# Squared-ReLU path of the MLP up blocks: quadrant shift folded into the ScalarE squares, followed by full-width VectorE transposes

A Trainium2 kernel in raw Bass, reviewed for correctness before it was run.

## The reference

~~~python
import math
import jax, jax.numpy as jnp
from jax import lax
import numpy as np
D_MODEL = 2048
BATCH = 1
SEQ = 256
DEPTH = 2
CHUNK = 64
EPS = 1e-6
RET_HEADS = 8
RET_DK = 128
RET_DV = 128
RET_QK_WIDTH = RET_HEADS * RET_DK
RET_WIDTH = RET_HEADS * RET_DV
LRU_WIDTH = D_MODEL // 2
LRU_BLOCKS = 8
LRU_BW = LRU_WIDTH // LRU_BLOCKS
CONV_WIDTH = 4
LRU_C = 8.0
HYB_IN = 2 * RET_QK_WIDTH + 2 * RET_WIDTH + 2 * LRU_WIDTH
HYB_OUT = RET_WIDTH + LRU_WIDTH
ROPE_BASE = 10000.0
ATT_HEADS = 32
ATT_KV = 4
ATT_GROUP = ATT_HEADS // ATT_KV
ATT_HD = 64
ATT_QKV = (ATT_HEADS + 2 * ATT_KV) * ATT_HD
WINDOW = 128
WIN_CHUNKS = WINDOW // CHUNK
FF = 4 * D_MODEL
N_EVEN = (DEPTH + 1) // 2
N_ODD = DEPTH // 2
kernel_name = 'hybrid_retention_rglru_swa_sink_trunk'
def rmsnorm(x, w):
    xf = x.astype(jnp.float32)
    y = xf * lax.rsqrt(jnp.mean(xf * xf, axis=-1, keepdims=True) + EPS)
    return (y * w.astype(jnp.float32)).astype(x.dtype)
def rotary(x, pos):
    half = x.shape[-1] // 2
    freqs = ROPE_BASE ** (-jnp.arange(half, dtype=jnp.float32) / half)
    ang = pos[:, None] * freqs[None, :]
    cos = jnp.cos(ang)[None, :, None, :]
    sin = jnp.sin(ang)[None, :, None, :]
    x1, x2 = x[..., :half], x[..., half:]
    return jnp.concatenate([x1 * cos - x2 * sin, x1 * sin + x2 * cos], axis=-1)
def retention(q, k, v):
    B, S, H, dk = q.shape
    dv = v.shape[-1]
    N = S // CHUNK
    log_g = jnp.log1p(-jnp.power(2.0, -5.0 - jnp.arange(H, dtype=jnp.float32)))
    j = jnp.arange(CHUNK, dtype=jnp.float32)
    dmat = jnp.exp(log_g[:, None, None] * jnp.abs(j[:, None] - j[None, :]))
    qc = q.reshape(B, N, CHUNK, H, dk)
    kc = k.reshape(B, N, CHUNK, H, dk)
    vc = v.reshape(B, N, CHUNK, H, dv)
    s_intra = jnp.einsum('bnjhd,bnlhd->bnhjl', qc, kc) * dmat[None, None]
    intra = jnp.einsum('bnhjl,bnlhe->bnjhe', s_intra, vc)
    k_dec = kc * jnp.exp(log_g[None, :] * (CHUNK - 1 - j)[:, None])[:, :, None]
    kv = jnp.einsum('bnlhd,bnlhe->nbhde', k_dec, vc)
    chunk_decay = jnp.exp(log_g * CHUNK)[None, :, None, None]
    def step(state, kv_i):
        return chunk_decay * state + kv_i, state
    _, s_before = lax.scan(step, jnp.zeros_like(kv[0]), kv)
    q_dec = qc * jnp.exp(log_g[None, :] * (j + 1.0)[:, None])[:, :, None]
    inter = jnp.einsum('bnjhd,nbhde->bnjhe', q_dec, s_before)
    return (intra + inter).reshape(B, S, H, dv)
def lru_combine(e1, e2):
    a1, b1 = e1
    a2, b2 = e2
    return a1 * a2, a2 * b1 + b2
def rg_lru_block(xb, gate, conv_w, conv_b, w_a, b_a, w_x, b_x, lam):
    B, S, W = xb.shape
    xf = xb.astype(jnp.float32)
    xp = jnp.pad(xf, ((0, 0), (CONV_WIDTH - 1, 0), (0, 0)))
    xc = conv_b.astype(jnp.float32) + xp[:, 0:S] * conv_w[0]
    for tap in range(1, CONV_WIDTH):
        xc = xc + xp[:, tap:tap + S] * conv_w[tap]
    xblk = xc.reshape(B, S, LRU_BLOCKS, LRU_BW)
    r = jax.nn.sigmoid(jnp.einsum('bsnc,ncd->bsnd', xblk, w_a.astype(jnp.float32)).reshape(B, S, W) + b_a)
    i = jax.nn.sigmoid(jnp.einsum('bsnc,ncd->bsnd', xblk, w_x.astype(jnp.float32)).reshape(B, S, W) + b_x)
    log_a = -LRU_C * r * jax.nn.softplus(-lam.astype(jnp.float32))
    a = jnp.exp(log_a)
    mult = jnp.sqrt(-jnp.expm1(2.0 * log_a))
    mult = jnp.where(jnp.arange(S)[None, :, None] == 0, 1.0, mult)
    b = mult * i * xc
    _, h = lax.associative_scan(lru_combine, (a, b), axis=1)
    return h * jax.nn.gelu(gate.astype(jnp.float32), approximate=True)
def hybrid_mixer(h, w_in, ret_norm_w, conv_w, conv_b, w_a, b_a, w_x, b_x, lam, w_out, pos):
    B, S, _ = h.shape
    proj = h @ w_in
    cuts = [RET_QK_WIDTH, 2 * RET_QK_WIDTH, 2 * RET_QK_WIDTH + RET_WIDTH,
            2 * RET_QK_WIDTH + 2 * RET_WIDTH, 2 * RET_QK_WIDTH + 2 * RET_WIDTH + LRU_WIDTH]
    q, k, v, g, xb, gate = jnp.split(proj, cuts, axis=-1)
    q = rotary(q.reshape(B, S, RET_HEADS, RET_DK).astype(jnp.float32), pos) * (RET_DK ** -0.5)
    k = rotary(k.reshape(B, S, RET_HEADS, RET_DK).astype(jnp.float32), pos)
    v = v.reshape(B, S, RET_HEADS, RET_DV).astype(jnp.float32)
    o = retention(q, k, v)
    o = o * lax.rsqrt(jnp.mean(o * o, axis=-1, keepdims=True) + EPS)
    o = o.reshape(B, S, RET_WIDTH) * ret_norm_w.astype(jnp.float32)
    ret_out = o * jax.nn.silu(g.astype(jnp.float32))
    lru_out = rg_lru_block(xb, gate, conv_w, conv_b, w_a, b_a, w_x, b_x, lam)
    merged = jnp.concatenate([ret_out, lru_out], axis=-1).astype(h.dtype)
    return merged @ w_out
def shift_chunks(t, s):
    if s == 0:
        return t
    n = t.shape[1]
    pad = [(0, 0)] * t.ndim
    pad[1] = (s, 0)
    return jnp.pad(t, pad)[:, :n]
def swa_sink_attention(h, w_qkv, sinks, w_out):
    B, S, _ = h.shape
    N = S // CHUNK
    qkv = h @ w_qkv
    q, k, v = jnp.split(qkv, [ATT_HEADS * ATT_HD, (ATT_HEADS + ATT_KV) * ATT_HD], axis=-1)
    q = q.reshape(B, N, CHUNK, ATT_KV, ATT_GROUP, ATT_HD)
    k = k.reshape(B, N, CHUNK, ATT_KV, ATT_HD)
    v = v.reshape(B, N, CHUNK, ATT_KV, ATT_HD)
    backs = list(range(WIN_CHUNKS - 1, -1, -1))
    keys = jnp.concatenate([shift_chunks(k, s) for s in backs], axis=2)
    vals = jnp.concatenate([shift_chunks(v, s) for s in backs], axis=2)
    key_back = (WIN_CHUNKS - 1) - jnp.arange(WIN_CHUNKS * CHUNK) // CHUNK
    valid = jnp.arange(N)[:, None] >= key_back[None, :]
    scores = jnp.einsum('bnqkgd,bnskd->bnkgqs', q, keys).astype(jnp.float32) * (ATT_HD ** -0.5)
    scores = jnp.where(valid[None, :, None, None, None, :], scores, -1e30)
    sink = sinks.astype(jnp.float32).reshape(ATT_KV, ATT_GROUP)[None, None, :, :, None, None]
    m = jnp.maximum(jnp.max(scores, axis=-1, keepdims=True), sink)
    p = jnp.exp(scores - m)
    probs = p / (jnp.sum(p, axis=-1, keepdims=True) + jnp.exp(sink - m))
    out = jnp.einsum('bnkgqs,bnskd->bnqkgd', probs.astype(vals.dtype), vals)
    return out.reshape(B, S, ATT_HEADS * ATT_HD) @ w_out
def sqrelu_mlp(h, w_up, w_down):
    u = jax.nn.relu(h @ w_up)
    return (u * u) @ w_down
def setup_inputs(seed: int = 0) -> dict:
    key = jax.random.key(seed)
    ks = jax.random.split(key, 20)
    f32 = jnp.float32
    nrm = lambda k, shape, scale: jax.random.normal(k, shape, f32) * scale
    u = jax.random.uniform(ks[10], (N_EVEN, LRU_WIDTH), f32, 0.9, 0.999)
    a0 = u ** (1.0 / LRU_C)
    lam = jnp.log(a0) - jnp.log1p(-a0)
    return {
        'x': nrm(ks[0], (BATCH, SEQ, D_MODEL), 1.0),
        'norm_mix_w': 1.0 + nrm(ks[1], (DEPTH, D_MODEL), 0.02),
        'norm_mlp_w': 1.0 + nrm(ks[2], (DEPTH, D_MODEL), 0.02),
        'final_norm_w': 1.0 + nrm(ks[3], (D_MODEL,), 0.02),
        'hyb_w_in': nrm(ks[4], (N_EVEN, D_MODEL, HYB_IN), D_MODEL ** -0.5),
        'ret_norm_w': 1.0 + nrm(ks[5], (N_EVEN, RET_WIDTH), 0.02),
        'lru_conv_w': nrm(ks[6], (N_EVEN, CONV_WIDTH, LRU_WIDTH), CONV_WIDTH ** -0.5),
        'lru_conv_b': nrm(ks[7], (N_EVEN, LRU_WIDTH), 0.01),
        'lru_w_a': nrm(ks[8], (N_EVEN, LRU_BLOCKS, LRU_BW, LRU_BW), LRU_BW ** -0.5),
        'lru_b_a': nrm(ks[9], (N_EVEN, LRU_WIDTH), 0.01),
        'lru_w_x': nrm(ks[11], (N_EVEN, LRU_BLOCKS, LRU_BW, LRU_BW), LRU_BW ** -0.5),
        'lru_b_x': nrm(ks[12], (N_EVEN, LRU_WIDTH), 0.01),
        'lru_lambda': lam,
        'hyb_w_out': nrm(ks[13], (N_EVEN, HYB_OUT, D_MODEL), HYB_OUT ** -0.5),
        'attn_w_qkv': nrm(ks[14], (N_ODD, D_MODEL, ATT_QKV), D_MODEL ** -0.5),
        'attn_sinks': nrm(ks[15], (N_ODD, ATT_HEADS), 0.5),
        'attn_w_out': nrm(ks[16], (N_ODD, ATT_HEADS * ATT_HD, D_MODEL), (ATT_HEADS * ATT_HD) ** -0.5),
        'mlp_w_up': nrm(ks[17], (DEPTH, D_MODEL, FF), D_MODEL ** -0.5),
        'mlp_w_down': nrm(ks[18], (DEPTH, FF, D_MODEL), FF ** -0.5),
    }
def reference(x, norm_mix_w, norm_mlp_w, final_norm_w, hyb_w_in, ret_norm_w, lru_conv_w,
              lru_conv_b, lru_w_a, lru_b_a, lru_w_x, lru_b_x, lru_lambda, hyb_w_out,
              attn_w_qkv, attn_sinks, attn_w_out, mlp_w_up, mlp_w_down):
    pos = jnp.arange(x.shape[1], dtype=jnp.float32)
    for layer in range(DEPTH):
        h = rmsnorm(x, norm_mix_w[layer])
        if layer % 2 == 0:
            e = layer // 2
            y = hybrid_mixer(h, hyb_w_in[e], ret_norm_w[e], lru_conv_w[e], lru_conv_b[e],
                             lru_w_a[e], lru_b_a[e], lru_w_x[e], lru_b_x[e], lru_lambda[e],
                             hyb_w_out[e], pos)
        else:
            o = layer // 2
            y = swa_sink_attention(h, attn_w_qkv[o], attn_sinks[o], attn_w_out[o])
        x = x + y.astype(x.dtype)
        h = rmsnorm(x, norm_mlp_w[layer])
        x = x + sqrelu_mlp(h, mlp_w_up[layer], mlp_w_down[layer]).astype(x.dtype)
    return rmsnorm(x, final_norm_w)
_drawn_inputs = setup_inputs
def setup_inputs(seed=0):
    import zlib
    import numpy as np
    out = dict(_drawn_inputs(seed))
    spreads = {}
    factors = {'norm_mix_w': 2.779,
     'final_norm_w': 8.704,
     'ret_norm_w': 6.304,
     'lru_conv_b': 3.024,
     'lru_b_a': 64.0,
     'lru_b_x': 64.0,
     'attn_sinks': 64.0,
     'norm_mlp_w': 8.0}
    for name, (base, spread) in spreads.items():
        noise = np.random.default_rng([zlib.crc32(name.encode()), seed]).standard_normal(out[name].shape)
        drawn = base * np.exp(spread * noise) if base else spread * noise
        out[name] = __import__('jax').numpy.asarray(drawn.astype(out[name].dtype))
    for name, factor in factors.items():
        out[name] = (out[name] * factor).astype(out[name].dtype)
    return out
~~~

## The kernel before

This version passed the check below.

Parts that the change does not touch are left out, as marked.

~~~python
from contextlib import ExitStack
import numpy as np
import concourse.bass as bass
from concourse import mybir
from concourse.alu_op_type import AluOpType as ALU
ACT = mybir.ActivationFunctionType
F32 = mybir.dt.float32
F32R = mybir.dt.float32r
AX_X = mybir.AxisListType.X
P = 128
QUAD = 32
QUADRANTS = P // QUAD
D_MODEL = 2048
SEQ = 256
TT = SEQ // P
KT = D_MODEL // P
NB = 512
COLS = D_MODEL // NB
FF = 4 * D_MODEL
CHUNKS = FF // D_MODEL
CHUNK = 64
EPS = 1e-6
RET_HEADS = 8
RET_DK = 128
HG = NB // RET_DK
LRU_BLOCKS = 8
LG = LRU_BLOCKS // 2
TAPS = 4
LRU_C = 8.0
GELU_2C = 2.0 * float(np.sqrt(2.0 / np.pi))
HD = 64
GROUP = 8
KV = 4
PAIRS = GROUP // 2
SCALE = HD ** -0.5
MASKED = -1e30
DECAY_W = SEQ + P
UNITS = 4
HALVES = 8
RING = 4
AHEAD = 4
MIX_IN = [("xb", 0), ("gate", 0), ("q", 0), ("k", 0), ("v", 0), ("g", 0),
          ("xb", 1), ("gate", 1), ("q", 1), ("k", 1), ("v", 1), ("g", 1)]
MIX_COL = {"q": 0, "k": 2, "v": 4, "g": 6, "xb": 8, "gate": 10}
RESIDUAL = [("res", j) for j in range(COLS)]
def mlp_blocks(last_kind):
    blocks = []
    for c in range(CHUNKS):
        blocks += [("up", j) for j in range(COLS)]
        blocks += [(last_kind if c == CHUNKS - 1 else "down", j) for j in range(COLS)]
    return blocks
BLOCKS = (MIX_IN + RESIDUAL + mlp_blocks("res")
          + [("kv", 0)] + [("aq", g) for g in range(KV)] + RESIDUAL + mlp_blocks("fin"))
NBLK = len(BLOCKS)
MIX_OUT0 = len(MIX_IN)
MLP0 = MIX_OUT0 + COLS
QKV0 = MLP0 + 2 * CHUNKS * COLS
ATT_OUT0 = QKV0 + 1 + KV
MLP1 = ATT_OUT0 + COLS
PERIOD = 2 * COLS
NORM_OF = [0] * MIX_OUT0 + [None] * COLS + [1] * 32 + [2] * (1 + KV) + [None] * COLS + [3] * 32
BY_ACT = {"xb", "gate", "q", "k", "v", "g", "kv", "aq", "up"}
TURNED = {"xb", "gate", "q", "k", "g", "kv", "aq", "up", "res"}
DIRECT = {"xb", "kv", "aq"}
BY_QUADRANT = {"up", "res"} | DIRECT
SPLIT = {"g", "up", "res"}
PLAIN = TURNED - SPLIT - DIRECT
FROM_STAGE = {"gate"}
TURN_AT = {"q": 4, "k": 4, "g": 4, "gate": 2}
QUADRANTS_AT = {kind: {1: 4, 2: 6, 3: 6} for kind in BY_QUADRANT}
QUADRANTS_AT["aq"] = {0: 16}
QUADRANTS_EARLY = {1: 6, 2: 10}
QUADRANTS_PAIR = {6: 4, 7: 4, 8: 4, 9: 4}
STATIONARY_STARTS = ({MIX_OUT0, MLP0, QKV0, ATT_OUT0, MLP1}
                     | {m + PERIOD * c + COLS for m in (MLP0, MLP1) for c in range(CHUNKS)})
PAIR_CHUNKS = CHUNKS - 1
PAIRS0 = {m + PERIOD * c + COLS + 2 * n for m in (MLP0, MLP1) for c in range(PAIR_CHUNKS) for n in range(2)}
PAIRS1 = {b + 1 for b in PAIRS0}
FIRST_PAIRS = {m + PERIOD * c + COLS for m in (MLP0, MLP1) for c in range(PAIR_CHUNKS)}
PAIR_STEPS = [("P", 1), ("L", 2), ("P", 5), ("L", 3), ("P", 2), ("P", 6), ("P", 4), ("L", 4), ("P", 7),
              ("L", 5), ("P", 3), ("R", 2), ("R", 3), ("R", 4), ("R", 5), ("R", 6), ("R", 7), (None, 0),
              ("L", 6), ("L", 7)]
PAIR_SPLIT = 17
STEP_OF = {what: k for k, what in enumerate(PAIR_STEPS)}
PAIR_UNITS = [("L", 0), ("R", 0), ("L", 1), ("L", 2), ("R", 1), ("R", 2), ("R", 3), ("L", 3)]
PAIR_FREE = [STEP_OF["P", 4] + 1, STEP_OF["P", 3] + 1, STEP_OF["L", 3] + 1, STEP_OF["L", 5] + 1,
             STEP_OF["R", 3] + 1, STEP_OF["R", 5] + 1, STEP_OF["R", 7] + 1, STEP_OF["L", 7] + 1]
PIECE_OF = {1: (0, 0), 5: (0, 0), 6: (0, 0), 2: (0, 1), 4: (0, 1), 7: (1, 0), 3: (1, 1)}
SUM_AFTER = {STEP_OF["P", 1]: 5, STEP_OF["L", 2]: 7, STEP_OF["P", 5]: 6, STEP_OF["P", 2]: 4}
SUM_COUNT = {5: 1, 7: 2, 6: 3, 4: 4}
LAST_TURNED_AT = STEP_OF["R", 6]
WOVEN = ({MIX_OUT0, QKV0, ATT_OUT0}
         | {m + COLS * n for m in (MLP0, MLP1) for n in range(2 * CHUNKS)}) - PAIRS0
NSTEP = [PAIR_SPLIT if b in PAIRS0 else len(PAIR_STEPS) - PAIR_SPLIT if b in PAIRS1 else HALVES
         for b in range(NBLK)]
STEP0 = [sum(NSTEP[:b]) for b in range(NBLK + 1)]
def ring(b, k):
    return (STEP0[b] + k) % RING
# ... lines 99 to 120 left out
WOVEN_ORDER = ([(0, k) for k in range(6)] + [(1, 0), (1, 1), (0, 6), (0, 7)]
               + [(1, k) for k in range(2, 8)])
ATT_ORDER = ([(0, k) for k in range(6)] + [(1, k) for k in range(4)] + [(0, 6), (0, 7)]
             + [(1, k) for k in range(4, 8)])
def piece(b, k):
# ... lines 126 to 129 left out
    return b, k
def late(b):
    if b in (ATT_OUT0, ATT_OUT0 + 1):
        return 4 if b == ATT_OUT0 else 1
    if b + 1 in FIRST_PAIRS:
        return 1
    return 2 if b in WOVEN else 0
LRU_IN_SLOT = {2: 0, 3: 1, 4: 2, 5: 3, 8: 4, 9: 5, 10: 6, 11: 7}
LRU_BEFORE = {2: 4, 4: 6, 5: 8}
CONV_AT = [2, 1, 1, 2]
def lru_steps(b, k):
    return [(LRU_IN_SLOT[b - d], d * HALVES + k) for d in (1, 0) if b - d in LRU_IN_SLOT]
ATT_AT = {"scores": 3, "max": 3, "exp": 4, "turn": 7, "value": 8, "out": 9, "low": 8}
def att_steps(b, k):
    return [(BLOCKS[b - 1 - d][1], d * HALVES + k) for d in (1, 0)
            if QKV0 < b - 1 - d < ATT_OUT0]
def quadrants_at(kind, b):
    if b + 1 in FIRST_PAIRS:
        return QUADRANTS_PAIR
    return QUADRANTS_EARLY if b == ATT_OUT0 else QUADRANTS_AT[kind]
def total(kinds, each):
    out = [0]
    for kind, _ in BLOCKS:
        out.append(out[-1] + (each if kind in kinds else 0))
    return out
INIT_HALVES = 2 * COLS
X_TURN_AT = {2: 2, 4: 3}
ZEROS_GROUPS = 2
PIECED = 4
SUMS_AT = {1: 0, 2: 1, 4: 2, 5: 3}
N_EVAC_ACT = total(BY_ACT, TT)
N_EVAC_DVE = total({"res", "down", "fin"}, TT)
N_TURNED = total(TURNED, 2)
N_MOVED = total(TURNED - DIRECT, 2)
N_SPLIT = total(SPLIT, 2)
def out_at(kind, b):
    return (max(quadrants_at(kind, b)) if kind in BY_QUADRANT else TURN_AT[kind]) + 1 + late(b)
N_SQUARED = total({"up"}, TT)
N_SUMS = total({"res", "fin"}, TT)
SUMMED_FIRST = N_SUMS[NBLK - 1] + TT * COLS
class Slot:
    def __init__(self, b, i=None):
        self.b, self.i = b, i
    def plus(self, start, per):
        return start if self.i is None else self.i * per + start
    def halves(self, n):
        per = STEP0[self.b + PERIOD] - STEP0[self.b] if self.i is not None else 0
        return self.plus(STEP0[self.b] + n, per)
    def pairs(self, per, n, b=None):
        return self.plus(per * sum(p < (self.b if b is None else b) for p in PAIRS0) + n, 2 * per)
    def chunks(self, per, n):
        return self.plus(per * sum(p + 1 < self.b for p in FIRST_PAIRS) + n, per)
    def count(self, table, at, more=0):
        x = self.b + at
        per = table[x + PERIOD] - table[x] if self.i is not None else 0
        return self.plus(table[x] + more, per)
def run_slots(engine, body):
# ... lines 187 to 211 left out
def build(nc, t):
    ctx = ExitStack()
    with ctx:
        def sb(name, shape, dt=F32):
            return ctx.enter_context(nc.sbuf_tensor(name, shape, dt))
        def sem(name):
            return ctx.enter_context(nc.semaphore(name))
# ... lines 219 to 241 left out
        AREA = 10764
        area = sb("area", [P, AREA])
        place = {"at": 0}
        def take(*shape):
            n = int(np.prod(shape))
            at = place["at"]
            place["at"] = at + n
            assert place["at"] <= AREA, (place["at"], AREA)
            v = area[:, at:at + n]
            if len(shape) == 2:
                v = v.rearrange("p (a b) -> p a b", a=shape[0])
            if len(shape) == 3:
                v = v.rearrange("p (a b c) -> p a b c", a=shape[0], b=shape[1])
            return v
        decay = take(HG, DECAY_W)
        gate_w = take(2, LG, P)
        xb_t = take(LG, TAPS - 1 + SEQ)
        gate_t = take(LG, SEQ)
        q_t = take(HG, SEQ)
        k_t = take(HG, SEQ)
        o_tok = take(TT, NB)
        v_tok = o_tok
        p_ret = take(2, DECAY_W)
        xc = take(SEQ)
        ri = take(2, SEQ)
        a_lru = take(SEQ)
        th = take(SEQ)
        h_lru = take(SEQ)
        gel, gel2 = junk[:, 0:SEQ], junk[:, SEQ:2 * SEQ]
        ret_ms = take(TT * HG)
        ret_inv = take(TT * HG)
        sig_g = q_t.rearrange("p a b -> p (a b)").rearrange("p (t n) -> p t n", t=TT)
        rot_tmp = o_tok
        place["at"] = 0
        kk_t = take(KV, SEQ)
        qq_t = take(PAIRS, SEQ)
        v_att = take(TT, KV * HD)
        v_even = take(2, KV * HD)
        probs = take(TT, GROUP, P)
        probs_t = take(TT, GROUP, P)
        sink = take(KV, GROUP)
        mx = take(TT, GROUP)
        neg_m = take(TT, GROUP)
        den = take(TT, GROUP)
        den_s = take(TT, GROUP)
        den_i = take(TT, GROUP)
        final_w = take(D_MODEL)
        s_sum = take(4, 2, P)
        acc = ctx.enter_context(nc.psum_tensor("acc", [P, 2, TT, NB], F32))
        bank = ctx.enter_context(nc.psum_tensor("bank", [P, 4, NB], F32))
# ... lines 292 to 376 left out
        V_NORM = [0, KT, 2 * KT, 3 * KT]
        V_RET, V_CONV = 4 * KT, 4 * KT + 8
        V_CB, V_BA, V_BX, V_LAM = V_CONV + 32, V_CONV + 40, V_CONV + 48, V_CONV + 56
# ... lines 380 to 493 left out
        def _(pool):
# ... lines 495 to 500 left out
            for name, r0, n in (("ret_norm_w", 0, 8), ("lru_conv_w", 8, 32), ("lru_conv_b", 40, 8),
                                ("lru_b_a", 48, 8), ("lru_b_x", 56, 8), ("lru_lambda", 64, 8)):
                src = t[name][0]
                src = src.rearrange("w (k p) -> (w k) p", p=P) if name == "lru_conv_w" else \
                    src.rearrange("(k p) -> k p", p=P)
                pool.dma_start(vec_rows[r0:r0 + n, 1, :], src).then_inc(vecs_loaded, 16)
            pool.dma_start(rope[:, :, :], t["rope"].rearrange("(t p) d -> p t d", p=P)).then_inc(rope_loaded, 16)
            def load_gate_w(half):
# ... lines 509 to 522 left out
            for n in range(LRU_BLOCKS):
                if n == LG:
# ... lines 525 to 527 left out
                    load_decay(1)
                pool.wait_ge(turned_out, INIT_HALVES + N_TURNED[1 + 6 * (n // LG) + 1])
                if n > 0:
                    pool.wait_ge(lru_done, n)
# ... lines 532 to 536 left out
                nc.gpsimd.tensor_tensor(gel2[:, :], gel[:, :], g, ALU.mult).then_inc(gelu_done, 1)
            pool.wait_ge(turned_out, INIT_HALVES + N_TURNED[MIX_OUT0])
            pool.dma_start(sink.rearrange("p g h -> p (g h)"), t["attn_sinks"][0].partition_broadcast(P)
                           ).then_inc(late_loaded, 16)
            pool.dma_start(final_w[:, :], t["final_norm_w"].partition_broadcast(P)).then_inc(final_loaded, 16)
        @block.scalar
        def _(act):
# ... lines 544 to 561 left out
            def turned_parts(hi, kt, scale, n_turned, n_banks, by_quadrant=False):
                act.wait_ge(turned, n_turned)
                src = (turn if by_quadrant else bank)[:, n_banks, :].rearrange("p (k s) -> p k s", k=2)
                if scale is None:
                    nc.scalar.activation(hi[:, kt:kt + 2, :], src, ACT.Copy).then_inc(turned_hi, 1)
                else:
                    nc.scalar.activation(hi[:, kt, :], src[:, 0, :], ACT.Copy, scale=vec(scale))
                    nc.scalar.activation(hi[:, kt + 1, :], src[:, 1, :], ACT.Copy,
                                         scale=vec(scale + 1)).then_inc(turned_hi, 1)
            def square_sums(norm, j):
                for tt in range(TT):
                    if (norm, j, tt) == (0, 0, 0):
                        act.wait_ge(zeros_done, ZEROS_GROUPS)
                    else:
                        act.wait_ge(summed, TT * (COLS * norm + j) + tt)
                    nc.scalar.activation(junk[:, :], x[:, tt, j * NB:(j + 1) * NB], ACT.Square,
                                         accum_out=sums[:, norm, tt, j:j + 1]).then_inc(summed, 1)
            def root(norm):
                act.wait_ge(ms_ready, norm + 1)
                nc.scalar.activation(rms[:, norm, :], ms[:, norm, :], ACT.Sqrt).then_inc(rms_ready, 1)
            def leave(slot, kind, j):
                b = slot.b - 1
                act.wait_ge(half_used, slot.halves(late(b)))
                if b > 0 and BLOCKS[b - 1][0] in DIRECT:
                    act.wait_ge(turned_out, slot.count(N_TURNED, -1, INIT_HALVES))
                norm = NORM_OF[b]
                act.wait_ge(rinv_ready, norm + 1)
                for tt in range(TT):
                    src = acc[:, b % 2, tt, :]
                    s = rinv[:, norm, tt:tt + 1]
                    if kind == "g":
                        nc.scalar.activation(sig_g[:, tt, :], src, ACT.Sigmoid, scale=s).then_inc(sig_g_done, 1)
                    if kind == "v":
                        ins = nc.scalar.activation(v_tok[:, tt, :], src, ACT.Copy, scale=s)
                    elif kind == "kv":
                        nc.scalar.activation(v_att[:, tt, :], src[:, KV * HD:], ACT.Copy, scale=s)
                        ins = nc.scalar.activation(
                            stage[:, tt, :].rearrange("p (g two d) -> p g two d", g=KV, two=2),
                            src[:, 0:KV * HD].rearrange("p (g d) -> p g d", g=KV).unsqueeze(2)
                            .broadcast_to([P, KV, 2, HD]), ACT.Copy, scale=s)
                    else:
                        ins = nc.scalar.activation(stage[:, tt, :], src, ACT.Relu if kind == "up" else ACT.Copy, scale=s)
                    ins.then_inc(evac_act, 1)
                if kind == "up":
                    for tt in range(TT):
                        act.wait_ge(evac_act, slot.count(N_EVAC_ACT, -1, tt + 1))
                        nc.scalar.activation(stage[:, tt, :], stage[:, tt, :], ACT.Square).then_inc(squared, 1)
            def lru(n, step):
                if step == 5:
                    act.wait_ge(gates_done, n + 1)
                    act.wait_ge(soft_ready, 1)
                    for m, col in enumerate((V_BA, V_BX)):
                        nc.scalar.activation(ri[:, m, :], bank[:, 3, m * SEQ:(m + 1) * SEQ], ACT.Sigmoid,
                                             bias=vec(col + n)).then_inc(sig_done, 1)
                    act.wait_ge(poly_done, n + 1)
                    nc.scalar.activation(gel[:, :], gel2[:, :], ACT.Sigmoid, scale=GELU_2C).then_inc(gelsig_done, 1)
                if step == 6:
                    act.wait_ge(sig_done, 2 * n + 1)
                    nc.scalar.activation(a_lru[:, :], ri[:, 0, :], ACT.Exp,
# ... lines 621 to 637 left out
            def attention(g, k):
                if g == 0 and k == 1:
                    nc.scalar.activation(soft[:, 0, 0:1], soft[:, 1, 0:1], ACT.Exp)
                for tt in range(TT) if k == ATT_AT["exp"] else ():
# ... lines 642 to 647 left out
                    nc.scalar.activation(den_s[:, tt, :], den_s[:, tt, :], ACT.Exp).then_inc(exp_done, 1)
                for tt in range(TT) if k == ATT_AT["turn"] else ():
                    act.wait_ge(probs_turned, TT * g + tt + 1)
                    nc.scalar.activation(probs_t[:, tt],
# ... lines 652 to 658 left out
            def tokens(slot):
                act.wait_ge(tokens_added, slot.chunks(4, 4))
                nc.scalar.activation(s_hi[:, :, :, :], s_sum[:, :, :, :], ACT.Copy).then_inc(tokens_hi, 1)
            def post(slot, k):
                b = slot.b - 1
                if b < 0:
                    return
                kind, j = BLOCKS[b]
                if b - 1 + COLS in FIRST_PAIRS and k == 6:
                    tokens(slot)
                if k == late(b) and kind in BY_ACT:
                    leave(slot, kind, j)
                if k == 1 + late(b) and kind in ("res", "fin"):
                    act.wait_ge(evac_dve, slot.count(N_EVAC_DVE, 0))
                    square_sums(next_norm(b), j)
                if kind in SPLIT and k == out_at(kind, b):
                    hi, _, kt, scale = target(b)
                    for m in range(2):
                        turned_parts(hi, kt + 2 * m, None if scale is None else scale + 2 * m,
                                     slot.count(N_MOVED, -1, INIT_HALVES + m + 1), m, kind in BY_QUADRANT)
                if k == 4 and kind == "res" and j == COLS - 1:
                    root(next_norm(b))
            act.dma_start(ident[:, :], t["ident"]).then_inc(ident_loaded, 16)
            act.dma_start(vec_rows[0:KT, 0, :],
                          t["norm_mix_w"][0].rearrange("(k p) -> k p", p=P)).then_inc(norm0_loaded, 16)
            act.wait_ge(zeroed, 1)
            nc.scalar.activation(soft[:, 0, 0:TAPS - 1], xb_t[:, 0, 0:TAPS - 1], ACT.Square).then_inc(table_loaded, 1)
            act.wait_ge(vecs_ready, 1)
            act.wait_ge(table_loaded, 1)
            def x_parts(j):
                for m in range(2):
                    turned_parts(a_hi, COLS * j + 2 * m, COLS * j + 2 * m, 2 * j + m + 1, 2 * (j % 2) + m)
            def first_half(h):
                for e in range(2):
                    act.wait_ge((x_turned, turned)[e], h + 1)
                    nc.scalar.activation(a_hi[:, 2 * h + e, :], x_part(h, e), ACT.Copy,
                                         scale=vec(2 * h + e)).then_inc((x_hi, turned_hi)[e], 1)
# ... lines 696 to 752 left out
        def _(dve):
# ... lines 754 to 806 left out
            def turned_parts(hi, lo, kt, scale, n_split, n_banks, by_quadrant=False):
                dve.wait_ge(turned_hi, n_split)
                src = (turn if by_quadrant else bank)[:, n_banks, :].rearrange("p (k s) -> p k s", k=2)
                if scale is None:
                    nc.vector.tensor_tensor(lo[:, kt:kt + 2, :], src, hi[:, kt:kt + 2, :].bitcast(F32),
                                            ALU.subtract).then_inc(turned_out, 1)
                else:
                    for e in range(2):
                        ins = nc.vector.scalar_tensor_tensor(
                            lo[:, kt + e, :], src[:, e, :], vec(scale + e), hi[:, kt + e, :].bitcast(F32),
                            ALU.mult, ALU.subtract)
                    ins.then_inc(turned_out, 1)
            def mean_square(norm, n_sums):
                dve.wait_ge(summed, n_sums)
# ... lines 821 to 847 left out
            def softplus():
                lam = vecs[:, V_LAM:V_LAM + LRU_BLOCKS]
                ab, z, nl, s, s2, p, neg8, pos4 = (soft[:, i, :] for i in range(8))
                link(nc.vector.tensor_scalar(nl, lam, -1.0, None, ALU.mult))
                nc.vector.tensor_tensor(ab, lam, nl, ALU.max).then_inc(soft_abs, 1)
                dve.wait_ge(soft_exp, 1)
                link(nc.vector.tensor_scalar(s, z, 2.0, None, ALU.add))
# ... lines 855 to 865 left out
            def lru(n, step):
# ... lines 867 to 877 left out
                if step == 6:
                    dve.wait_ge(th_done, n + 1)
                    nc.vector.tensor_scalar(th[:, :], th[:, :], 2.0 ** -116, None, ALU.max).then_inc(th_safe, 1)
                if step == 8:
                    dve.wait_ge(sig_done, 2 * n + 2)
# ... lines 883 to 916 left out
            def attention(g, k):
# ... lines 918 to 929 left out
                if k == ATT_AT["low"]:
# ... lines 931 to 934 left out
                    low_part(1)
                for tt in range(TT) if k == ATT_AT["max"] else ():
                    n = TT * g + tt
                    dve.wait_ge(scores_done, n + 1)
                    dve.wait_ge(late_loaded, 16)
                    link(nc.vector.tensor_reduce(mx[:, tt, :], scores(tt), AX_X, ALU.max))
                    by_e = sink[:, g, :].rearrange("p (q e) -> p e q", e=2)
                    m = mx[:, tt, :].rearrange("p (e q) -> p e q", e=2)
                    link(nc.vector.scalar_tensor_tensor(m, m, SCALE, by_e, ALU.mult, ALU.max))
                    nc.vector.tensor_tensor(den_s[:, tt, :].rearrange("p (e q) -> p e q", e=2), by_e, m, ALU.subtract)
                    nc.vector.tensor_scalar(neg_m[:, tt, :], mx[:, tt, :], -1.0, None,
# ... lines 946 to 948 left out
                    dve.wait_ge(exp_done, n + 1)
                    link(nc.vector.tensor_tensor(den_i[:, tt, :], den[:, tt, :], den_s[:, tt, :], ALU.add))
                    link(nc.vector.reciprocal(den_i[:, tt, :], den_i[:, tt, :]))
                    nc.vector.tensor_tensor(probs[:, tt], probs[:, tt],
                                            den_i[:, tt, :].unsqueeze(2).broadcast_to([P, GROUP, P]),
                                            ALU.mult).then_inc(probs_ready, 1)
            def turn_quadrants(slot, k, kind, j):
                at = {tick + late(slot.b - 1): n for tick, n in quadrants_at(kind, slot.b - 1).items()}
                if k not in at:
                    return
                if k == min(at):
                    dve.wait_ge(turned_out, slot.count(N_TURNED, -1, INIT_HALVES))
                if k == min(at) and kind == "up":
                    dve.wait_ge(squared, slot.count(N_SQUARED, 0))
                if k == min(at) and kind == "res":
                    dve.wait_ge(evac_dve, slot.count(N_EVAC_DVE, 0))
                if k == min(at) and kind in DIRECT:
                    dve.wait_ge(evac_act, slot.count(N_EVAC_ACT, 0))
                src = x[:, :, j * NB:(j + 1) * NB] if kind == "res" else stage
                src = src.rearrange("p t (k f c) -> p t k f c", k=COLS, f=QUADRANTS)
                if kind in DIRECT:
                    tile = {"xb": xb_t[:, :, TAPS - 1:], "kv": kk_t, "aq": qq_t}[kind]
                    dst = tile.rearrange("p k (t a c) -> p t k a c", t=TT, a=QUADRANTS)
                else:
                    dst = turn.rearrange("p m (k t a c) -> p t (m k) a c", k=2, t=TT, a=QUADRANTS)
                done = sum(n for tick, n in at.items() if tick < k)
                for n in range(done, done + at[k]):
                    a, f = divmod(n, QUADRANTS)
                    ins = nc.vector.transpose(dst[f * QUAD:(f + 1) * QUAD, :, :, a, :],
                                              src[a * QUAD:(a + 1) * QUAD, :, :, f, :])
                if k == max(at):
                    ins.then_inc(turned_out if kind in DIRECT else turned, 2)
            def plain_target(kind, j):
                tile = {"gate": gate_t, "q": q_t, "k": k_t}[kind]
                return lambda m: tile[:, 2 * m:2 * m + 2, :]
            def post(slot, k):
                b = slot.b - 1
                if b < 0:
                    return
                kind, j = BLOCKS[b]
                if k == late(b) and kind in ("res", "down", "fin"):
                    dve.wait_ge(half_used, slot.halves(late(b)))
                    for tt in range(TT):
                        c = BLOCKS[b + (b in PAIRS0) - (b in PAIRS1)][1]
                        xs = x[:, tt, c * NB:(c + 1) * NB]
                        nc.vector.tensor_tensor(xs, xs, accumulator(b, tt), ALU.add).then_inc(evac_dve, 1)
                if k == 1 + late(b):
                    if kind in "qk":
                        dve.wait_ge(rope_loaded, 16)
                        dve.wait_ge(evac_act, slot.count(N_EVAC_ACT, 0))
                        rotate()
                    if kind == "g":
                        for tt in range(TT):
                            dve.wait_ge(evac_act, slot.count(N_EVAC_ACT, -1, tt + 1))
                            link(nc.vector.tensor_tensor(turn[:, tt, :], stage[:, tt, :], sig_g[:, tt, :], ALU.mult))
                            nc.vector.tensor_tensor(turn[:, tt, :], turn[:, tt, :], o_tok[:, tt, :],
                                                    ALU.mult).then_inc(gated, 1)
                    if kind == "kv":
                        dve.wait_ge(evac_act, slot.count(N_EVAC_ACT, 0))
                        nc.vector.memset(v_even[0:CHUNK, 0, :], 0.0)
                        nc.vector.tensor_copy(v_even[CHUNK:P, 0, :], v_att[0:CHUNK, 0, :])
                        nc.vector.tensor_copy(v_even[0:CHUNK, 1, :], v_att[CHUNK:P, 0, :])
                        nc.vector.tensor_copy(v_even[CHUNK:P, 1, :], v_att[0:CHUNK, 1, :]).then_inc(values_ready, 1)
                if kind in BY_QUADRANT:
                    turn_quadrants(slot, k, kind, j)
                if kind in TURNED and k == out_at(kind, b):
                    for m in range(2):
                        if kind in SPLIT:
                            hi, lo, kt, scale = target(b)
                            turned_parts(hi, lo, kt + 2 * m, None if scale is None else scale + 2 * m,
                                         slot.count(N_SPLIT, -1, INIT_HALVES + m + 1), m, kind in BY_QUADRANT)
                        elif kind in PLAIN:
                            dve.wait_ge(turned, slot.count(N_MOVED, -1, INIT_HALVES + m + 1))
                            nc.vector.tensor_copy(plain_target(kind, j)(m),
                                                  bank[:, m, :].rearrange("p (k s) -> p k s", k=2)
                                                  ).then_inc(turned_out, 1)
                if slot.b in PAIRS0:
                    add_part(slot, k)
                if b + COLS in FIRST_PAIRS and k == out_at(kind, b):
                    add_tokens(slot)
                if b + COLS in FIRST_PAIRS and k == HALVES - 1:
                    dve.wait_ge(tokens_added, slot.chunks(4, 4))
                if b - 1 + COLS in FIRST_PAIRS and k == 7:
                    tokens_rest(slot)
                if k == 3 + late(b) and kind == "fin" and j < COLS - 1:
                    weigh(j)
                if k == 3 and kind == "res" and j == COLS - 1:
                    mean_square(next_norm(b), slot.count(N_SUMS, 0, TT * COLS))
                if k == 5 and kind == "res" and j == COLS - 1:
                    inverse(next_norm(b))
            nc.vector.memset(junk[:, :], 0.0).then_inc(junk_zeroed, 1)
# ... lines 1040 to 1045 left out
            def first_half(h):
                for e in range(2):
                    dve.wait_ge((x_hi, turned_hi)[e], h + 1)
                    kt = 2 * h + e
                    nc.vector.scalar_tensor_tensor(
                        a_lo[:, kt, :], x_part(h, e), vec(kt), a_hi[:, kt, :].bitcast(F32),
                        ALU.mult, ALU.subtract).then_inc((x_lo, turned_out)[e], 1)
                    dve.wait_ge((hi_first, hi_ready)[e], h + 1)
                    nc.vector.tensor_tensor(w_lo[:, h, e, :], raw[:, h // 2, 2 * (h % 2) + e, :],
# ... lines 1055 to 1093 left out
            for tt in range(TT):
# ... lines 1095 to 1098 left out
                if tt < TT - 1:
                    nc.vector.tensor_tensor(xs, xs, done, ALU.add).then_inc(evac_dve, 1)
                else:
                    left, right = slice(0, NB // 2), slice(NB // 2, NB)
                    nc.vector.tensor_tensor(xs[:, left], xs[:, left], done[:, left], ALU.add).then_inc(evac_dve, 1)
                    link(nc.vector.tensor_tensor(xs[:, right], xs[:, right], done[:, right], ALU.add))
                    dve.wait_ge(tile_done, tt + 2)
# ... lines 1106 to 1119 left out
        def _(pe):
# ... lines 1121 to 1165 left out
            def turn_x(h):
# ... lines 1167 to 1169 left out
                if h == 3:
                    pe.wait_ge(turned_out, 2)
                for e in range(2):
                    for tt in range(TT):
                        c = (2 * h + e) * P
                        ins = nc.tensor.transpose(x_part(h, e)[:, tt * P:(tt + 1) * P], x[:, tt, c:c + P],
                                                  ident[:, :])
                    ins.then_inc((x_turned, turned)[e], 1)
            def first_products(h):
                for e in range(2):
# ... lines 1180 to 1183 left out
                    for tt in range(TT):
                        a, xh = acc[:, 0, tt, :], a_hi[:, kt, tt * P:(tt + 1) * P]
                        nc.tensor.matmul(a, xh, wh, start=kt == 0, stop=False)
                    pe.wait_ge((x_lo, turned_out)[e], h + 1)
                    for tt in range(TT):
                        a, xl = acc[:, 0, tt, :], a_lo[:, kt, tt * P:(tt + 1) * P]
# ... lines 1190 to 1211 left out
            def last_products(slot):
                b = slot.b
                for tt in range(TT):
# ... lines 1215 to 1229 left out
                    if tt < TT - 1:
                        ins.then_inc(tile_done, 1)
            def turn_block(src, banks, parts=(0, 1)):
                for m in parts:
                    for e in range(2):
                        for tt in range(TT):
                            c = (2 * m + e) * P
                            ins = nc.tensor.transpose(
                                bank[:, banks + m, e * SEQ + tt * P:e * SEQ + (tt + 1) * P],
                                src[:, tt, c:c + P], ident[:, :])
                    ins.then_inc(turned, 1)
            def post(slot):
                b = slot.b - 1
                kind, j = BLOCKS[b]
                if kind not in TURNED - BY_QUADRANT:
                    return
                if kind in FROM_STAGE:
                    pe.wait_ge(evac_act, slot.count(N_EVAC_ACT, 0))
                    src = stage
                elif kind in "qk":
                    pe.wait_ge(rotated, {("q", 0): 1, ("k", 0): 2, ("q", 1): 3, ("k", 1): 4}[(kind, j)])
                    src = turn
                else:
                    pe.wait_ge(gated, TT * (j + 1))
                    pe.wait_ge(ret_evac, TT * (j + 1))
                    src = turn
                pe.wait_ge(turned_out, slot.count(N_TURNED, -1, INIT_HALVES))
                turn_block(src, 0)
            def lru_gates(n):
                pe.wait_ge(conv_done, n + 1)
# ... lines 1260 to 1267 left out
            def ret_score(half, h):
                if h == 0:
                    pe.wait_ge(turned_out, INIT_HALVES + N_TURNED[4 + 6 * half])
                    pe.wait_ge(sig_done, 2 * (LG * (half + 1) - 1))
                if h >= 2:
# ... lines 1273 to 1277 left out
            def ret_value(half, h):
                if h == 0:
                    pe.wait_ge(evac_act, N_EVAC_ACT[5 + 6 * half])
                pe.wait_ge(ret_decayed, HG * half + h + 1)
                p = p_ret[:, h % 2, :]
# ... lines 1283 to 1293 left out
            def att_scores(g, tt):
                if tt == 0:
                    pe.wait_ge(masked, g + 1)
                    if g > 0:
                        pe.wait_ge(att_lo, TT * g)
                    pe.wait_ge(turned_out, INIT_HALVES + N_TURNED[QKV0 + 2 + g])
                for q in range(PAIRS):
                    for e in range(2):
# ... lines 1302 to 1345 left out
            def body(slot):
                b = slot.b
                if b >= 2:
                    if BLOCKS[b - 2][0] in BY_ACT:
                        pe.wait_ge(evac_act, slot.count(N_EVAC_ACT, -1))
                    else:
                        pe.wait_ge(evac_dve, slot.count(N_EVAC_DVE, -1))
                if b in STATIONARY_STARTS:
                    pe.wait_ge(turned_out, slot.count(N_TURNED, -1, INIT_HALVES))
                for k in range(NSTEP[b]):
                    what = pair_step(b, k)
# ... lines 1357 to 1361 left out
                    if b in FIRST_PAIRS and k == LAST_TURNED_AT:
                        pe.wait_ge(turned_out, slot.count(N_TURNED, 0, INIT_HALVES))
                    if what == ("R", 2):
                        pe.wait_ge(part_added, slot.pairs(4, 4))
                    if b == 0 and k >= PIECED:
                        pe.wait_ge(turned_out, k + 1)
                    if b == MIX_OUT0 and k in LRU_BEFORE:
                        pe.wait_ge(lru_lo, LRU_BEFORE[k])
# ... lines 1370 to 1373 left out
                    if b in WOVEN and k == HALVES - 2:
                        if BLOCKS[b - 1][0] in BY_ACT:
                            pe.wait_ge(evac_act, slot.count(N_EVAC_ACT, 0))
                        else:
                            pe.wait_ge(evac_dve, slot.count(N_EVAC_DVE, 0))
                    if b - 1 in STATIONARY_STARTS and k == 0:
                        pe.wait_ge(turned_out, slot.count(N_TURNED, -1, INIT_HALVES))
                    if b == 0 and k < PIECED:
                        first_products(k)
# ... lines 1383 to 1386 left out
                    if b == 0 and k == 5:
                        pe.wait_ge(vecs_loaded, 144)
                        pe.wait_ge(turned_out, INIT_HALVES)
                        nc.tensor.transpose(bank[:, 2, 0:4 * KT], vec_rows[0:4 * KT, 0, :], ident[0:4 * KT, 0:4 * KT])
                        nc.tensor.transpose(bank[:, 2, 4 * KT:136], vec_rows[0:72, 1, :],
                                            ident[0:72, 0:72]).then_inc(vecs_turned, 1)
                    if b == 0 and k in X_TURN_AT:
                        j = X_TURN_AT[k]
                        pe.wait_ge(x_loaded[j], 16)
                        pe.wait_ge(turned_out, 2 * (j - 1))
                        turn_block(x[:, :, j * NB:(j + 1) * NB], 2 * (j % 2))
                    if b > 0:
# ... lines 1399 to 1409 left out
_INS = ["x", "norm_mix_w", "norm_mlp_w", "final_norm_w", "hyb_w_in", "ret_norm_w", "lru_conv_w", "lru_conv_b",
        "lru_w_a", "lru_b_a", "lru_w_x", "lru_b_x", "lru_lambda", "hyb_w_out", "attn_w_qkv", "attn_sinks",
        "attn_w_out", "mlp_w_up", "mlp_w_down"]
def kernel(**inputs):
# ... lines 1414 to 1419 left out
    for name, a in given.items():
        arrays[f"in_{name}"] = a
        tensors[name] = nc.dram_tensor(f"in_{name}", a.shape, mybir.dt.from_np(a.dtype), kind="ExternalInput").ap()
    tensors["out"] = nc.dram_tensor("out_y", (1, SEQ, D_MODEL), F32, kind="ExternalOutput").ap()
# ... lines 1424 to 1427 left out
~~~

## The change

The change takes load off the Vector engine in the MLP up blocks. ScalarE used to square `stage` in place, and VectorE then did sixteen 32-partition transposes that also moved data between quadrants. Now ScalarE squares from `stage` into a new buffer `shifted`, placing each 32-partition piece in its target quadrant, spread over several ticks. VectorE then needs only four 128-partition block transposes into `turn`.

~~~diff
--- before.py
+++ after.py
@@ -61,17 +61,19 @@
 NORM_OF = [0] * MIX_OUT0 + [None] * COLS + [1] * 32 + [2] * (1 + KV) + [None] * COLS + [3] * 32
 BY_ACT = {"xb", "gate", "q", "k", "v", "g", "kv", "aq", "up"}
 TURNED = {"xb", "gate", "q", "k", "g", "kv", "aq", "up", "res"}
 DIRECT = {"xb", "kv", "aq"}
-BY_QUADRANT = {"up", "res"} | DIRECT
+BY_QUADRANT = {"res"} | DIRECT
+BY_VECTOR = BY_QUADRANT | {"up"}
 SPLIT = {"g", "up", "res"}
 PLAIN = TURNED - SPLIT - DIRECT
 FROM_STAGE = {"gate"}
 TURN_AT = {"q": 4, "k": 4, "g": 4, "gate": 2}
 QUADRANTS_AT = {kind: {1: 4, 2: 6, 3: 6} for kind in BY_QUADRANT}
 QUADRANTS_AT["aq"] = {0: 16}
 QUADRANTS_EARLY = {1: 6, 2: 10}
-QUADRANTS_PAIR = {6: 4, 7: 4, 8: 4, 9: 4}
+SQUARES_AT = {0: 4, 1: 6, 2: 6}
+SQUARES_PAIR = {2: 2, 3: 2, 4: 2, 5: 2, 6: 2, 7: 2, 8: 2, 9: 2}
 STATIONARY_STARTS = ({MIX_OUT0, MLP0, QKV0, ATT_OUT0, MLP1}
                      | {m + PERIOD * c + COLS for m in (MLP0, MLP1) for c in range(CHUNKS)})
 PAIR_CHUNKS = CHUNKS - 1
 PAIRS0 = {m + PERIOD * c + COLS + 2 * n for m in (MLP0, MLP1) for c in range(PAIR_CHUNKS) for n in range(2)}
@@ -142,11 +144,11 @@
 ATT_AT = {"scores": 3, "max": 3, "exp": 4, "turn": 7, "value": 8, "out": 9, "low": 8}
 def att_steps(b, k):
     return [(BLOCKS[b - 1 - d][1], d * HALVES + k) for d in (1, 0)
             if QKV0 < b - 1 - d < ATT_OUT0]
+def squares_at(b):
+    return SQUARES_PAIR if b + 1 in FIRST_PAIRS else SQUARES_AT
 def quadrants_at(kind, b):
-    if b + 1 in FIRST_PAIRS:
-        return QUADRANTS_PAIR
     return QUADRANTS_EARLY if b == ATT_OUT0 else QUADRANTS_AT[kind]
 def total(kinds, each):
     out = [0]
     for kind, _ in BLOCKS:
@@ -162,10 +164,12 @@
 N_TURNED = total(TURNED, 2)
 N_MOVED = total(TURNED - DIRECT, 2)
 N_SPLIT = total(SPLIT, 2)
 def out_at(kind, b):
+    if kind == "up":
+        return max(squares_at(b)) + 2 + late(b)
     return (max(quadrants_at(kind, b)) if kind in BY_QUADRANT else TURN_AT[kind]) + 1 + late(b)
-N_SQUARED = total({"up"}, TT)
+N_SQUARED = total({"up"}, 1)
 N_SUMS = total({"res", "fin"}, TT)
 SUMMED_FIRST = N_SUMS[NBLK - 1] + TT * COLS
 class Slot:
     def __init__(self, b, i=None):
@@ -271,8 +275,10 @@
         ret_ms = take(TT * HG)
         ret_inv = take(TT * HG)
         sig_g = q_t.rearrange("p a b -> p (a b)").rearrange("p (t n) -> p t n", t=TT)
         rot_tmp = o_tok
+        place["at"] = 0
+        shifted = take(QUADRANTS, TT * NB // QUADRANTS).rearrange("p a (t k c) -> p a t k c", t=TT, k=COLS)
         place["at"] = 0
         kk_t = take(KV, SEQ)
         qq_t = take(PAIRS, SEQ)
         v_att = take(TT, KV * HD)
@@ -601,12 +607,23 @@
                             .broadcast_to([P, KV, 2, HD]), ACT.Copy, scale=s)
                     else:
                         ins = nc.scalar.activation(stage[:, tt, :], src, ACT.Relu if kind == "up" else ACT.Copy, scale=s)
                     ins.then_inc(evac_act, 1)
-                if kind == "up":
-                    for tt in range(TT):
-                        act.wait_ge(evac_act, slot.count(N_EVAC_ACT, -1, tt + 1))
-                        nc.scalar.activation(stage[:, tt, :], stage[:, tt, :], ACT.Square).then_inc(squared, 1)
+            def squares(slot, k):
+                b = slot.b - 1
+                at = {tick + late(b): n for tick, n in squares_at(b).items()}
+                if k not in at:
+                    return
+                if k == min(at):
+                    act.wait_ge(evac_act, slot.count(N_EVAC_ACT, 0))
+                src = stage.rearrange("p t (k f c) -> p t k f c", k=COLS, f=QUADRANTS)
+                done = sum(n for tick, n in at.items() if tick < k)
+                for n in range(done, done + at[k]):
+                    a, f = divmod(n, QUADRANTS)
+                    ins = nc.scalar.activation(shifted[f * QUAD:(f + 1) * QUAD, a], src[a * QUAD:(a + 1) * QUAD, :, :, f, :],
+                                               ACT.Square)
+                if k == max(at):
+                    ins.then_inc(squared, 1)
             def lru(n, step):
                 if step == 5:
                     act.wait_ge(gates_done, n + 1)
                     act.wait_ge(soft_ready, 1)
@@ -667,16 +684,18 @@
                 if b - 1 + COLS in FIRST_PAIRS and k == 6:
                     tokens(slot)
                 if k == late(b) and kind in BY_ACT:
                     leave(slot, kind, j)
+                if kind == "up":
+                    squares(slot, k)
                 if k == 1 + late(b) and kind in ("res", "fin"):
                     act.wait_ge(evac_dve, slot.count(N_EVAC_DVE, 0))
                     square_sums(next_norm(b), j)
                 if kind in SPLIT and k == out_at(kind, b):
                     hi, _, kt, scale = target(b)
                     for m in range(2):
                         turned_parts(hi, kt + 2 * m, None if scale is None else scale + 2 * m,
-                                     slot.count(N_MOVED, -1, INIT_HALVES + m + 1), m, kind in BY_QUADRANT)
+                                     slot.count(N_MOVED, -1, INIT_HALVES + m + 1), m, kind in BY_VECTOR)
                 if k == 4 and kind == "res" and j == COLS - 1:
                     root(next_norm(b))
             act.dma_start(ident[:, :], t["ident"]).then_inc(ident_loaded, 16)
             act.dma_start(vec_rows[0:KT, 0, :],
@@ -957,10 +976,8 @@
                 if k not in at:
                     return
                 if k == min(at):
                     dve.wait_ge(turned_out, slot.count(N_TURNED, -1, INIT_HALVES))
-                if k == min(at) and kind == "up":
-                    dve.wait_ge(squared, slot.count(N_SQUARED, 0))
                 if k == min(at) and kind == "res":
                     dve.wait_ge(evac_dve, slot.count(N_EVAC_DVE, 0))
                 if k == min(at) and kind in DIRECT:
                     dve.wait_ge(evac_act, slot.count(N_EVAC_ACT, 0))
@@ -977,8 +994,17 @@
                     ins = nc.vector.transpose(dst[f * QUAD:(f + 1) * QUAD, :, :, a, :],
                                               src[a * QUAD:(a + 1) * QUAD, :, :, f, :])
                 if k == max(at):
                     ins.then_inc(turned_out if kind in DIRECT else turned, 2)
+            def turn_shifted(slot, k):
+                if k != out_at("up", slot.b - 1) - 1:
+                    return
+                dve.wait_ge(turned_out, slot.count(N_TURNED, -1, INIT_HALVES))
+                dve.wait_ge(squared, slot.count(N_SQUARED, 0))
+                dst = turn.rearrange("p m (k t a c) -> p t (m k) a c", k=2, t=TT, a=QUADRANTS)
+                for a in range(QUADRANTS):
+                    ins = nc.vector.transpose(dst[:, :, :, a, :], shifted[:, a])
+                ins.then_inc(turned, 2)
             def plain_target(kind, j):
                 tile = {"gate": gate_t, "q": q_t, "k": k_t}[kind]
                 return lambda m: tile[:, 2 * m:2 * m + 2, :]
             def post(slot, k):
@@ -1010,14 +1036,16 @@
                         nc.vector.tensor_copy(v_even[0:CHUNK, 1, :], v_att[CHUNK:P, 0, :])
                         nc.vector.tensor_copy(v_even[CHUNK:P, 1, :], v_att[0:CHUNK, 1, :]).then_inc(values_ready, 1)
                 if kind in BY_QUADRANT:
                     turn_quadrants(slot, k, kind, j)
+                if kind == "up":
+                    turn_shifted(slot, k)
                 if kind in TURNED and k == out_at(kind, b):
                     for m in range(2):
                         if kind in SPLIT:
                             hi, lo, kt, scale = target(b)
                             turned_parts(hi, lo, kt + 2 * m, None if scale is None else scale + 2 * m,
-                                         slot.count(N_SPLIT, -1, INIT_HALVES + m + 1), m, kind in BY_QUADRANT)
+                                         slot.count(N_SPLIT, -1, INIT_HALVES + m + 1), m, kind in BY_VECTOR)
                         elif kind in PLAIN:
                             dve.wait_ge(turned, slot.count(N_MOVED, -1, INIT_HALVES + m + 1))
                             nc.vector.tensor_copy(plain_target(kind, j)(m),
                                                   bank[:, m, :].rearrange("p (k s) -> p k s", k=2)
@@ -1240,9 +1268,9 @@
                     ins.then_inc(turned, 1)
             def post(slot):
                 b = slot.b - 1
                 kind, j = BLOCKS[b]
-                if kind not in TURNED - BY_QUADRANT:
+                if kind not in TURNED - BY_VECTOR:
                     return
                 if kind in FROM_STAGE:
                     pe.wait_ge(evac_act, slot.count(N_EVAC_ACT, 0))
                     src = stage
~~~

## The check

The check is the build for the chip, then a run in the instruction-level simulator with its race detector on. The run must end, and the outputs must be finite and agree with the reference within bounds. The ways it can end:

A. it passes
B. a data race: two accesses to the same memory (SBUF, PSUM or DRAM) that nothing orders, a PSUM bank conflict among them
C. a semaphore race: a wait that different increments can meet, or an increment or clear that is not ordered with a wait and can change what the wait sees
D. deadlock or hang: instructions wait on each other for ever, whether the build finds the cycle, the simulator stops, or the run times out
E. NaN or inf turns up in an output or on the way
F. wrong values: finite, but they differ from the reference by more than the check allows
G. a read of memory that was never written or still holds another tile's data, or an access out of bounds
H. the build refuses the kernel: no space, an operand or instruction that the hardware rules do not allow, or a check of the builder such as low-precision accumulation
I. the chip stops the program with an error

## The review, before the run

**Layout.** `shifted` is `take(4, 256)` viewed as [128, a=4, t=2, k=4, c=32]. Each square reads `src[a*QUAD:(a+1)*QUAD, :, :, f, :]`, which is [32, 2, 4, 32], and writes `shifted[f*QUAD:(f+1)*QUAD, a]`, the same shape. The old transpose put piece (a, f) into `dst[f quadrant, :, :, a, :]`. The new `nc.vector.transpose(dst[:, :, :, a, :], shifted[:, a])` does the same for all four f at once. The Trainium skill's page "VectorE: DVE Perf Modes" says the engine transposes each 32×32 block independently, so no quadrant mixes with another. The squares number 4+6+6 = 16 in `SQUARES_AT` and 8·2 = 16 in `SQUARES_PAIR`, so every byte of `shifted` is written.

**Operand form.** ScalarE already uses three free dimensions in the `kv` evacuation. The input and output start partitions differ, but both are multiples of 32. VectorE already shifts this way; ScalarE doing so is new in the visible code.

**Read after write on `stage`.** `leave` runs before `squares` at tick `late(b)`. The first square then waits `evac_act >= slot.count(N_EVAC_ACT, 0)`, which covers both evacuations of this block.

**`shifted`, ScalarE to VectorE.** `squared` now rises once per block, on the last square. `N_SQUARED = total({"up"}, 1)` matches, and the loop step is 4 per `PERIOD`. `turn_shifted` waits `slot.count(N_SQUARED, 0)`, which includes the current block. Signalling only on the last of several in-order instructions is the pattern `turned_parts` already used.

**`shifted`, reuse by the next block.** ScalarE's `turned_parts` waits on `turned`, raised by the last transpose, at `out_at`, inside the same slot. The next block's squares come in the next slot. `out_at` is 6 for j=0, 4 for j=1 and 2, and 12 (of 17 steps) for j=3 before a pair. In the last chunk j=3 gives 4. The next `leave` into `stage` is ordered by the same chain.

**`turn`.** `turn_shifted` keeps the wait on `turned_out` for the previous block. VectorE's lo part follows `turned_hi`, so ScalarE's hi part and VectorE's lo part have both finished reading the old contents. Both `turned_parts` calls pass `kind in BY_VECTOR`, so they read `turn` and not `bank`. PE's `post` now tests `TURNED - BY_VECTOR`, and no extra PE transpose raises `turned`.

**Aliasing.** `shifted` covers columns 0..1023 of `area`. In the first layout that lies inside `decay` (1536 columns), whose retention use ends before the MIX_OUT blocks. In the second it is exactly `kk_t` (4·256). In MLP0 it is used before `kk_t` is written, and VectorE has by then waited on every `squared`. In MLP1 the last PE score read precedes the `half_used` that `leave` waits for. `final_w` (7280 on) and `s_sum` (9328 on) do not overlap it.

**Deadlock.** VectorE at tick `out_at - 1` waits for ScalarE at `out_at - 2`, and ScalarE at `out_at` waits for VectorE at `out_at - 1`. These cross waits always point to an earlier tick. In the pair slot the output moves from tick 11 to 12. PE first needs it at `LAST_TURNED_AT`, which is step 15. PE's wait at ("R", 2), step 11, needs `part_added`. Even if that add falls in VectorE tick 11 behind `turn_shifted`, it needs only ScalarE tick 10, which can run with PE steps 0..10 finished. The ordinary blocks keep the old `out_at`, so `add_tokens` at tick 6 is unmoved.

**Leftovers.** `quadrants_at` is no longer reached with "up": `out_at` returns first and `turn_quadrants` is guarded by `BY_QUADRANT`. Dropping its pair branch is safe, because b+1 in `FIRST_PAIRS` is always an up block.

**Numerics.** ReLU, square, transpose and split keep their order and stay fp32.

The place deserving the least trust is the region at offset 0 of `area`, since omitted lines could hold another alias live in the MLP. Next is the pair slot's later tick against the omitted `add_part`.

Chances: A 83%, B 6%, C 1%, D 3%, E 1%, F 3%, G 1%, H 2%, I 0%.

Forecast: A

## The result

The version passed the check. It also gave the right result on a Trainium2 chip.

## Why

The version passed the simulator check with its race detector and gave the right result on a Trainium2 chip. No run with a wait or table left out is shown, so the slips below are worked from the code and were not run.

**Layout.** Square (a, f) writes `shifted[f*QUAD:(f+1)*QUAD, a]` from quadrant a of `stage`. The old transpose sent the same piece to `dst[f*QUAD:(f+1)*QUAD, :, :, a, :]`. The quadrant move is now done by ScalarE, so `nc.vector.transpose(dst[:, :, :, a, :], shifted[:, a])` only has to turn 32×32 blocks without moving them between quadrants. Swapping a and f in the output would exchange blocks and give finite wrong values. `SQUARES_AT` and `SQUARES_PAIR` both add up to 16; a smaller sum would leave part of `shifted` without this block's data.

**Hand-over to VectorE.** ScalarE raises `squared` once per up block, after the last square. `N_SQUARED = total({"up"}, 1)` was changed to match, and `dve.wait_ge(squared, slot.count(N_SQUARED, 0))` includes the current block. With the old `TT` per block, VectorE would wait for 2 at the first up block. ScalarE's squares come first in code and would raise 1. ScalarE would then wait for `turned` in `turned_parts`, which VectorE raises only after its own wait: a deadlock.

**Reuse of `stage` and `shifted`.** The first square waits for `slot.count(N_EVAC_ACT, 0)`, so both halves of `stage` are written. ScalarE's `turned_parts` in the same slot waits for `turned`, which `ins.then_inc(turned, 2)` raises after the fourth transpose. The next block's squares come later in ScalarE's order.

**Routing.** Three tests changed together to `BY_VECTOR`. Had either `turned_parts` call kept `BY_QUADRANT`, it would read `bank` instead of `turn`.

**Ticks.** VectorE transposes at `out_at - 1`, one tick after the last square, and the hi and lo parts follow at `out_at`. The ordinary values stay at 6 and 4. Before a pair the value goes from 11 to 12. PE's wait for that output is at `LAST_TURNED_AT`, step 15, so the extra tick fits.

**Alias.** `shifted` takes columns 0 to 1023 of `area`, inside `decay` and equal to `kk_t`. `leave` waits `act.wait_ge(rinv_ready, norm + 1)`: 2 in the first MLP and 4 in the second. The norm is built from the residual blocks, which consume the mixer's or the attention's result, so the first square in each MLP comes after those tables' last use. An offset that covered `final_w` instead would have destroyed a vector loaded early and needed at the end.

The evidence does not settle which of these orders the detector relied on, nor whether the change made the kernel faster. Bodies such as `add_part` and `inverse` are left out, so their part rests on the passing run.

## On a chip

Same-engine order needs care on the chip: the Trainium skill's page "VectorE: DVE Perf Modes" says a Vector instruction can read stale data from the one before it without a semaphore, and reports the same of a ScalarE accumulator output that the next op takes as its scale. The `evac_act` wait before the squares covers such a read-after-write on ScalarE. The stated chip run gave the right result, so the cross-quadrant ScalarE writes and the full-width transposes worked there. Speed is not shown.

## The review in hindsight

The forecast was right. It was decided by following the count change through every user: "`squared` now rises once per block, on the last square. `N_SQUARED = total({"up"}, 1)` matches", and by checking that all the routing tests moved to `BY_VECTOR` together. Working out `out_at` per block, including the move from 11 to 12 against step 15, closed the deadlock question as far as the printed lines allow.

One argument was weaker than it needed to be. The review says of `decay` that its "retention use ends before the MIX_OUT blocks", with no line quoted. PE's `post` for the last `g` block runs in slot `MIX_OUT0` and still waits for `ret_evac`, so the printed code does not show that end point. The claim was not needed: `act.wait_ge(rinv_ready, norm + 1)` in `leave` puts the first square after all four residual blocks. The same line closes the `kk_t` case in the second MLP, where the review relied on `half_used`. The review did rightly name this region as the least trusted.

## What to carry to other kernels

When a step moves from one engine to another, recount each semaphore that the steps on both engines raise, and follow the kind's set membership through every test that chooses a buffer or an engine. For a new buffer laid over old storage, name the order that puts its first write after the old contents' last use; here a wait already present for the data, `rinv_ready`, serves. Name also the order that puts the next contents' first write after the new buffer's last read; here VectorE writes `kk_t` only after it has waited for `turned_hi`, which ScalarE raises after its own wait for `turned`. If a tick moves, compare it with the first step that needs the output, with numbers for each special block.
